# Two-layer trunk: latent attention with Fourier mixing, spatial gating, gated feed-forward blocks

A Trainium2 kernel in Tile, and a series of changes to it. Each change is traced through the code, then its result is given.

`even_front` projects the input, normalises the latents, runs the Fourier branch and the attention heads, and leaves twelve pages in DRAM tiles `mix`; `out_proj` and `ffn` then accumulate into `self.acc`, and `odd_front`, `odd_out` and a second `ffn` form the second layer. The operands of `mm3` are each split into a high and a low float32r part, and `mm3` sums three TensorE products in PSUM. Weight units are loaded into `raw`, split by ScalarE and VectorE (or GpSimd) into `whi` and `wlo` slots, and dealt to the pools `wts` and `wtx` in the order of `self.wcycle`. Pools are stacked from the left or the right side of SBUF and closed by exit stacks or, for `vt` and `xT3`, by `__exit__` calls; a pool opened with `reuse_waits="tile"` waits for the earlier tiles in its bytes. Waits between engines and for slots are derived from the tile accesses in the order in which the code makes them.

## The inputs

The reference program's inputs, by name, type and shape:

~~~text
x: float32 [1, 1024, 1024]
even_w_in: float32 [1, 1024, 1216]
even_q_norm: float32 [1, 384]
even_w_uq: float32 [1, 384, 1536]
even_kv_norm: float32 [1, 256]
even_w_uk: float32 [1, 256, 1024]
even_w_uv: float32 [1, 256, 1024]
even_w_out: float32 [1, 1536, 1024]
odd_w_in: float32 [1, 1024, 4096]
odd_sgu_norm_g: float32 [1, 2048]
odd_sgu_norm_b: float32 [1, 2048]
odd_w_spatial: float32 [1, 8, 128, 128]
odd_b_spatial: float32 [1, 8, 128]
odd_w_out: float32 [1, 2048, 1024]
mix_ln_g: float32 [2, 1024]
mix_ln_b: float32 [2, 1024]
ffn_w_gate: float32 [2, 1024, 2816]
ffn_w_up: float32 [2, 1024, 2816]
ffn_w_down: float32 [2, 2816, 1024]
ffn_ln_g: float32 [2, 1024]
ffn_ln_b: float32 [2, 1024]
~~~

## The kernel

This version passes the check below.

~~~python
import math
from contextlib import ExitStack
import numpy as np
import concourse.bass as bass
import concourse.tile as tile
from concourse import mybir
from concourse.masks import make_identity
F32 = mybir.dt.float32
F32R = mybir.dt.float32r
AF = mybir.ActivationFunctionType
ALU = mybir.AluOpType
AX = mybir.AxisListType
P = 128
D = 1024
S = 1024
NT = S // P
HEADS = 8
QL = 384
KVL = 256
NOPE = 128
ROPE = 64
FG = 4
FD = 128
DFF = 2816
SGU = 2048
ALPHA = 4.0 ** 0.25
LN_EPS = 1e-5
RMS_EPS = 1e-6
QUICK = 6
LAG = 3
SCALE = (NOPE + ROPE) ** -0.5
def tables():
    inv = np.float32(1.0) / (np.float32(10000.0) ** (np.arange(0, ROPE, 2, dtype=np.float32) / np.float32(ROPE)))
    ang = np.arange(S, dtype=np.float32)[:, None] * inv.astype(np.float32)[None, :]
    c, s = np.cos(ang).T, np.sin(ang).T
    rope_c = np.concatenate([c, c, c, c], 0).astype(np.float32)
    rope_s = np.concatenate([-s, s, -s, s], 0).astype(np.float32)
    n = np.arange(FD, dtype=np.int64)
    a = 2.0 * np.pi * ((n[:, None] * n[None, :]) % FD) / FD
    norm = 1.0 / math.sqrt(float(S) * FD)
    cos, sin = np.cos(a) * norm, np.sin(a) * norm
    chan = np.concatenate([cos[:, :65], cos[:, :1], sin[:, :64], sin[:, :2]], 1).astype(np.float32)
    m = np.arange(S // 2, dtype=np.int64)
    b = 2.0 * np.pi * ((m[:, None] * m[None, :]) % S) / S
    seq = np.concatenate([np.cos(b), np.sin(b)], 0).astype(np.float32)
    seq = seq.reshape(4, 2, P, 512).transpose(0, 2, 1, 3)
    alt = np.where(np.arange(512) % 2 == 0, 1.0, -1.0).astype(np.float32)
    altc = np.repeat(alt[:P, None], 2, axis=1)
    return {
        "t_rope_c": np.ascontiguousarray(rope_c),
        "t_rope_s": np.ascontiguousarray(rope_s),
        "t_chan": np.ascontiguousarray(chan),
        "t_seq": np.ascontiguousarray(seq),
        "t_alt": np.ascontiguousarray(alt[None, :]),
        "t_altc": np.ascontiguousarray(altc),
    }
def layouts(i):
    c = np.ascontiguousarray
    f = {n: np.asarray(v) for n, v in i.items()}
    x = f["x"][0]
    def cols(w, width=P, kn=8):
        k, n = w.shape
        w = w.reshape(k // (kn * P), kn, P, n // width, width).transpose(3, 0, 2, 1, 4)
        return c(w.reshape(-1, P, kn * width))
    w_in = f["even_w_in"][0]
    kr = w_in[:, QL + KVL:QL + KVL + ROPE]
    w_in = np.concatenate([w_in[:, QL:QL + KVL], kr, kr, w_in[:, :QL], w_in[:, QL + KVL + ROPE:]], 1)
    uq = f["even_w_uq"][0].reshape(3, P, HEADS // 2, 2, NOPE + ROPE)
    rope = uq[..., NOPE:].transpose(2, 1, 0, 3, 4).reshape(HEADS // 2, P, 384)
    nope = uq[..., :NOPE].transpose(2, 1, 0, 3, 4).reshape(HEADS // 2, P, 768)
    uk = f["even_w_uk"][0].reshape(2, P, HEADS // 2, 256)
    uv = f["even_w_uv"][0].reshape(2, P, HEADS // 2, 256)
    o_in = f["odd_w_in"][0]
    low, high = np.arange(64), np.concatenate([[64], np.arange(127, 64, -1)])
    rows = [np.arange(HEADS * P)] + [HEADS * P + (2 * p + g) * FD + m for p in range(2) for m in (low, high) for g in range(2)]
    rows = np.concatenate(rows)
    return {
        "x": c(x),
        "xT": c(x.reshape(2, 512, 4, 2, P).transpose(0, 2, 4, 3, 1).reshape(2, 4, P, 1024)),
        "w_in": cols(w_in),
        "g_q": c(f["even_q_norm"][0].reshape(3, P).T),
        "g_kv": c(f["even_kv_norm"][0].reshape(2, P).T),
        "w_uqr": c(rope),
        "w_uqn": c(nope),
        "w_ukv": c(np.concatenate([uk, uv], 3).transpose(2, 1, 0, 3).reshape(HEADS // 2, P, 1024)),
        "w_out": c(f["even_w_out"][0][rows].reshape(12, P, D)),
        "o_u": cols(o_in[:, :SGU]),
        "o_v": cols(o_in[:, SGU:], 256, 4),
        "o_g": c(f["odd_sgu_norm_g"][0]),
        "o_b": c(f["odd_sgu_norm_b"][0]),
        "o_ws": c(f["odd_w_spatial"][0].transpose(2, 0, 1).reshape(P, 8 * P)),
        "o_bs": c(f["odd_b_spatial"][0].reshape(8 * P)),
        "o_out": c(f["odd_w_out"][0].reshape(16, P, D)),
        "ln_g": c(np.stack([f["mix_ln_g"], f["ffn_ln_g"]], 1)),
        "ln_b": c(np.stack([f["mix_ln_b"], f["ffn_ln_b"]], 1)),
        "w_gate": np.stack([cols(w) for w in f["ffn_w_gate"]]),
        "w_up": np.stack([cols(w) for w in f["ffn_w_up"]]),
        "w_down": c(f["ffn_w_down"].reshape(2, 22, P, D)),
    }
class Trunk:
    def __init__(self, tc, aps, out, dump=None, upto=99):
        self.tc, self.nc, self.a, self.out = tc, tc.nc, aps, out
        self.dump, self.upto = dump or {}, upto
        self.uid = 0
    def name(self, s):
        self.uid += 1
        return f"{s}{self.uid}"
    def pool(self, name, side, bufs=1):
        return self.tc.tile_pool(name=self.name(name), bufs=bufs, side=side, reuse_waits="tile")
    def sub(self, out, a, b):
        self.nc.vector.tensor_tensor(out, a, b, op=ALU.subtract)
    def split(self, hi, lo, src, eng=None):
        self.nc.scalar.copy(hi, src)
        (eng or self.nc.vector).tensor_tensor(lo, src, hi.bitcast(F32), op=ALU.subtract)
    def mm3(self, ps, l, r, start, stop):
        (lh, ll), (rh, rl) = l, r
        mm = self.nc.tensor.matmul
        mm(ps, lh, rh, start=start, stop=False)
        mm(ps, lh, rl, start=False, stop=False)
        mm(ps, ll, rh, start=False, stop=stop)
    def mm_bank(self, shape=(P, 512)):
        return self.ps.tile(list(shape), F32, tag="mm", name=self.name("mm"), bufs=4)
    def s_bank(self, shape=(P, 2, 512)):
        return self.ps.tile(list(shape), F32, tag="S", name=self.name("S"), bufs=2)
    def raw(self, src):
        nraw, _, width = self.wbufs
        r = self.wp.tile([P, width], F32, tag="raw", name=self.name("raw"), bufs=nraw)
        r = r[:, :src.shape[1]]
        self.last_x = self.nc.sync.dma_start(r, src).ins
        return r
    def unit(self, src, kn=None, eng=None):
        r = self.raw(src)
        n = src.shape[1]
        hi, lo = (t[:, :n] for t in self.wpair())
        self.split(hi, lo, r, eng)
        if kn is None:
            return hi, lo
        return tuple(t.rearrange("p (k c) -> p k c", k=kn) for t in (hi, lo))
    def open_weights(self, es, raw, split, width=1024):
        self.wp = es.enter_context(self.pool("wts", "left"))
        self.wbufs = raw, split, width
        self.wcycle, self.wcount = [(self.wp, split)], 0
    def more_weights(self, es, side, n):
        b = (self.wp, self.wbufs[1])
        x = (es.enter_context(self.pool("wtx", side)), n)
        self.wcycle, self.wcount = ([b, b, x] if n == 2 else [b, b, b, b, x]), 0
        self.wlast = [x] * n + [b] * 4
    def last_weights(self):
        self.wcycle, self.wcount = self.wlast, 0
    def less_weights(self):
        self.wcycle, self.wcount = [(self.wp, self.wbufs[1])], 0
    def wpair(self):
        pool, bufs = self.wcycle[self.wcount % len(self.wcycle)]
        self.wcount += 1
        return tuple(pool.tile([P, 1024], F32R, tag=t, name=self.name(t), bufs=bufs) for t in ("whi", "wlo"))
    def to_xT(self, src, t, xT, small=False):
        nc = self.nc
        hi, lo = xT[t // 4]
        c = slice((t % 4) * P, (t % 4 + 1) * P)
        n = 4 if small else 8
        for k0 in range(0, 8, n):
            ps = self.mm_bank((P, 4, P)) if small else self.s_bank((P, 8, P))
            for k in range(n):
                nc.tensor.transpose(ps[:, k, :], src[:, (k0 + k) * P:(k0 + k + 1) * P], self.ident)
            self.split(hi[:, k0:k0 + n, c], lo[:, k0:k0 + n, c], ps)
    def xT_tiles(self, pool):
        return [tuple(pool.tile([P, 8, 512], F32R, tag=f"x{h}{b}", name=self.name("xT")) for h in "hl") for b in range(2)]
    def projT(self, ps, u, xT, tb, off=0, kn=8, width=P):
        hi, lo = u
        xh, xl = xT[tb]
        for k in range(kn):
            c = slice(off, off + width)
            self.mm3(ps, (hi[:, k, c], lo[:, k, c]), (xh[:, k, :], xl[:, k, :]), k == 0, k == kn - 1)
    def dstep(self, pages, units, first, end=None):
        nc = self.nc
        n = len(pages)
        for t in range(NT):
            for c in range(2):
                ps = self.mm_bank()
                tc_, cc = slice(t * P, (t + 1) * P), slice(c * 512, (c + 1) * 512)
                for i, ((ph, pl), (wh, wl)) in enumerate(zip(pages, units)):
                    self.mm3(ps, (ph[:, tc_], pl[:, tc_]), (wh[:, cc], wl[:, cc]), i == 0, i == n - 1)
                if first:
                    nc.vector.scalar_tensor_tensor(self.acc[t][:, cc], self.acc[t][:, cc], ALPHA, ps, ALU.mult, ALU.add)
                else:
                    nc.vector.tensor_tensor(self.acc[t][:, cc], self.acc[t][:, cc], ps, op=ALU.add)
            if end is None:
                continue
            gb, xT, store, ahead = end
            self.ln_tile(self.acc[t], gb, t, xT is None)
            if store is not None:
                store(t)
            if t == 3 and ahead is not None:
                self.ahead = ahead()
            if xT is not None and t >= LAG:
                self.to_xT(self.acc[t - LAG], t - LAG, xT)
        if end is not None and end[1] is not None:
            self.pending = [lambda t=t: self.to_xT(self.acc[t], t, end[1], True) for t in range(NT - LAG, NT)]
    def pend(self):
        if self.pending:
            self.pending.pop(0)()
    def load_gb(self, pool, layer, i):
        g, b = self.a["ln_g"][layer, i], self.a["ln_b"][layer, i]
        gt = pool.tile([P, D], F32, tag="g", name=self.name("g"))
        bt = pool.tile([P, D], F32, tag="b", name=self.name("b"))
        self.nc.sync.dma_start(gt, g.partition_broadcast(P))
        self.nc.sync.dma_start(bt, b.partition_broadcast(P))
        return gt, bt
    def rstd_of(self, out, var, eps, mul=None):
        nc = self.nc
        n = out.shape[1]
        if mul is None:
            nc.vector.tensor_scalar(out, var, eps, None, op0=ALU.add)
        else:
            nc.vector.tensor_scalar(out, var, mul, eps, op0=ALU.mult, op1=ALU.add)
        nc.gpsimd.tensor_tensor(out, out, self.mhalf[:, :n], op=ALU.pow)
    def ln_tile(self, x, gb, t, final):
        nc = self.nc
        st = self.small.tile([P, 2, 6], F32, tag="st", name=self.name("st"))
        mv = self.small.tile([P, 2], F32, tag="mv", name=self.name("mv"))
        rs = self.small.tile([P, 1], F32, tag="rs", name=self.name("rs"))
        for c in range(2):
            nc.vector.bn_stats(st[:, c, :], x[:, c * 512:(c + 1) * 512])
        nc.vector.bn_aggr(mv, st)
        self.rstd_of(rs, mv[:, 1:2], LN_EPS)
        if final or t >= QUICK:
            n = 512 if final and t == NT - 1 else D
            for c in range(0, D, n):
                c = slice(c, c + n)
                nc.vector.scalar_tensor_tensor(x[:, c], x[:, c], mv[:, 0:1], gb[0][:, c], ALU.subtract, ALU.mult)
                nc.vector.scalar_tensor_tensor(x[:, c], x[:, c], rs, gb[1][:, c], ALU.mult, ALU.add)
                if final:
                    nc.sync.dma_start(self.out[0, t * P:(t + 1) * P, c], x[:, c])
            return
        nm = self.small.tile([P, 1], F32, tag="lm", name=self.name("lm"))
        nc.vector.tensor_scalar(nm, mv[:, 0:1], rs, -1.0, op0=ALU.mult, op1=ALU.mult)
        nc.scalar.activation(x, x, AF.Identity, bias=nm, scale=rs)
        nc.vector.tensor_tensor(x, x, gb[0], op=ALU.mult)
        nc.gpsimd.tensor_tensor(x, x, gb[1], op=ALU.add)
    def run(self):
        tc, nc, a = self.tc, self.nc, self.a
        with ExitStack() as top:
            self.ps = top.enter_context(tc.tile_pool(name="psum", bufs=2, space=bass.MemoryType.PSUM))
            dr = top.enter_context(tc.tile_pool(name="dram", bufs=1, space=bass.MemoryType.DRAM))
            cp = top.enter_context(self.pool("const", "left"))
            self.open_weights(top, 3, 4)
            self.small = top.enter_context(self.pool("small", "left", bufs=4))
            self.ident = cp.tile([P, P], F32, name="ident")
            make_identity(nc, self.ident)
            self.ones = cp.tile([P, P], F32, name="ones")
            nc.vector.memset(self.ones, 1.0)
            nc.scalar.copy(self.small.tile([P, 1], F32, tag="nm", name="warm"), self.ones[:, 0:1])
            self.mhalf = cp.tile([P, 8], F32, name="mhalf")
            nc.vector.memset(self.mhalf, -0.5)
            mix = [dr.tile([P, S], F32, name=f"mix{i}") for i in range(12)]
            xs = [dr.tile([P, D], F32, name=f"xs{i}") for i in range(NT)]
            self.pending, self.ahead = [], None
            self.even_front(mix)
            if self.upto <= 1:
                return
            with ExitStack() as e1:
                xp = e1.enter_context(self.pool("xT1", "right"))
                late = ExitStack()
                with ExitStack() as e2:
                    self.more_weights(e2, "left", 2)
                    self.mlp_pools(e2, "left", late, "right")
                    xT = self.out_proj(mix, xp)
                    xT2 = self.xT_tiles(xp)
                    store = lambda t: nc.gpsimd.dma_start(xs[t], self.acc[t])
                    self.ffn(0, xT, xT2, store, lambda: [self.unit(a["o_v"][i], 4, nc.gpsimd) for i in range(2)])
                self.less_weights()
                vt = self.pool("vt", "left")
                tpages = self.odd_front(xT2, vt.__enter__(), late)
            with ExitStack() as e2:
                self.more_weights(e2, "right", 1)
                self.mlp_pools(e2, "right", e2, "right")
                for t in range(NT):
                    nc.gpsimd.dma_start(self.acc[t], xs[t])
                self.odd_out(tpages, vt)
                self.ffn(1, self.xT3, None, None, None)
                self.xp3.__exit__(None, None, None)
    def dump_tiles(self, name, tiles):
        if name in self.dump:
            for i, t in enumerate(tiles):
                self.nc.sync.dma_start(self.dump[name][i * P:(i + 1) * P, :], t)
    def mlp_pools(self, es, side, late, late_side):
        ap = es.enter_context(self.pool("acc", side))
        self.hp = es.enter_context(self.pool("h", side, bufs=4))
        lp = late.enter_context(self.pool("acl", late_side))
        self.acc = [(ap if t < NT - LAG else lp).tile([P, D], F32, name=self.name("acc")) for t in range(NT)]
        self.gbp = es.enter_context(self.pool("gb", side))
        self.tp = es.enter_context(self.pool("mt", side, bufs=2))
    def hpair(self):
        return tuple(self.hp.tile([P, S], F32R, tag=t, name=self.name(t)) for t in ("hhi", "hlo"))
    def even_front(self, mix):
        nc, a = self.nc, self.a
        col = lambda i: self.unit(a["w_in"][i], 8)
        with ExitStack() as keep:
            cn = keep.enter_context(self.pool("cn", "left"))
            rc = cn.tile([P, S], F32, name="rope_c")
            rs = cn.tile([P, S], F32, name="rope_s")
            pair = lambda n: (cn.tile([P, S], F32R, name=n + "h"), cn.tile([P, S], F32R, name=n + "l"))
            cq = [pair(f"cq{i}") for i in range(3)]
            ckv = [pair(f"ckv{i}") for i in range(2)]
            kr = pair("kr")
            gq = cn.tile([P, 3], F32, name="gq")
            gkv = cn.tile([P, 2], F32, name="gkv")
            with ExitStack() as fs:
                fp = fs.enter_context(self.pool("fefo", "left"))
                fe = [fp.tile([P, 512], F32, name=f"fe{i}") for i in range(FG)]
                fo = [fp.tile([P, 512], F32, name=f"fo{i}") for i in range(FG)]
                f512 = fp.tile([P, FG], F32, name="f512")
                chan = fp.tile([P, 2, 66], F32, name="chan")
                with ExitStack() as es:
                    xp = es.enter_context(self.pool("xT0", "right"))
                    xT = self.xT_tiles(xp)
                    rp = es.enter_context(self.pool("craw", "right"))
                    craw = lambda: rp.tile([P, S], F32, tag="craw", name=self.name("craw"), bufs=3)
                    def load_x(tb, kc):
                        r = self.raw(a["xT"][tb, kc]) if tb else craw()
                        if tb == 0:
                            nc.sync.dma_start(r, a["xT"][tb, kc])
                        r = r.rearrange("p (k c) -> p k c", k=2)
                        hi, lo = xT[tb]
                        k = slice(kc * 2, kc * 2 + 2)
                        self.split(hi[:, k, :], lo[:, k, :], r)
                    first = [self.wpair()]
                    r0 = self.wp.tile([P, 1024], F32, tag="raw", name=self.name("raw"), bufs=3)
                    r1 = self.wp.tile([P, 1024], F32, tag="raw", name=self.name("raw"), bufs=3)
                    for h in range(2):
                        c = slice(h * 512, h * 512 + 512)
                        nc.sync.dma_start(r0[:, c], a["w_in"][0][:, c])
                        nc.sync.dma_start(r1[:, c], a["xT"][0, 0][:, c])
                        self.split(first[0][0][:, c], first[0][1][:, c], r0[:, c])
                        self.split(xT[0][0][:, h, :], xT[0][1][:, h, :], r1[:, c])
                    first[0] = tuple(t.rearrange("p (k c) -> p k c", k=8) for t in first[0])
                    load_x(0, 1)
                    first.append(col(1))
                    load_x(0, 2)
                    load_x(0, 3)
                    first.append(col(2))
                    nc.gpsimd.dma_start(gq, a["g_q"])
                    nc.gpsimd.dma_start(gkv, a["g_kv"])
                    nc.vector.tensor_scalar(gq, gq, SCALE, None, op0=ALU.mult)
                    kvr = [craw(), craw()]
                    for tb in range(2):
                        c = slice(tb * 512, (tb + 1) * 512)
                        pss = [self.mm_bank() for _ in first]
                        for k in range(8):
                            if tb == 1 and k % 2 == 0:
                                load_x(1, k // 2)
                            xh, xl = xT[tb]
                            for ps, (hi, lo) in zip(pss, first):
                                self.mm3(ps, (hi[:, k, :], lo[:, k, :]), (xh[:, k, :], xl[:, k, :]), k == 0, k == 7)
                        for i in range(2):
                            nc.scalar.copy(kvr[i][:, c], pss[i])
                        if tb == 0:
                            kr0 = self.rotate_a(rp, pss[2])
                            continue
                        with self.tc.issue_after(self.last_x):
                            nc.sync.dma_start(rc, a["t_rope_c"])
                            nc.sync.dma_start(rs, a["t_rope_s"])
                            nc.sync.dma_start(chan, a["t_chan"].rearrange("p (b c) -> p b c", b=2))
                        c0 = slice(0, 512)
                        rr = self.rotate_b(kr0, rc[:, c0], rs[:, c0])
                        self.split(kr[0][:, c0], kr[1][:, c0], rr)
                        rr = self.rotate(rp, pss[2], rc[:, c], rs[:, c])
                        self.split(kr[0][:, c], kr[1][:, c], rr)
                    def fold(g, between=None):
                        u = col(6 + g)
                        up = rp.tile([P, 512], F32, tag="fr", name=self.name("fr"), bufs=2)
                        ps0, ps1 = self.mm_bank(), self.mm_bank()
                        self.projT(ps0, u, xT, 0)
                        if between is not None:
                            next(between)
                        self.projT(ps1, u, xT, 1)
                        nc.scalar.copy(up, ps1)
                        rev = up[:, 511:0:-1]
                        nc.vector.tensor_tensor(fe[g][:, 1:512], ps0[:, 1:512], rev, op=ALU.add)
                        nc.vector.tensor_tensor(fo[g][:, 1:512], ps0[:, 1:512], rev, op=ALU.subtract)
                        nc.vector.tensor_copy(fe[g][:, 0:1], ps0[:, 0:1])
                        nc.vector.memset(fo[g][:, 0:1], 0.0)
                        nc.vector.tensor_copy(f512[:, g:g + 1], up[:, 0:1])
                    qr = []
                    def q_latent(i):
                        u = col(3 + i)
                        qr.append(craw())
                        for tb in range(2):
                            ps = self.mm_bank()
                            self.projT(ps, u, xT, tb)
                            nc.scalar.copy(qr[i][:, tb * 512:(tb + 1) * 512], ps)
                    kv = self.rms(kvr, gkv, ckv, rp)
                    next(kv)
                    fold(0, kv)
                    next(kv)
                    q_latent(0)
                    next(kv)
                    q_latent(1)
                    q_latent(2)
                    qn = self.rms(qr, gq, cq, rp)
                    next(qn)
                    fold(1, qn)
                    next(qn)
                    fold(2)
                    next(qn)
                    fold(3)
                self.fourier(fe, fo, f512, chan, mix)
            self.attention(cq, ckv, kr, rc, rs, mix)
    def rotate_a(self, pool, ps):
        nc = self.nc
        t = pool.tile([P, 512], F32, tag="rt", name=self.name("rt"))
        w = pool.tile([P, 512], F32, tag="rw", name=self.name("rw"))
        nc.scalar.copy(t, ps)
        for b in range(4):
            nc.sync.dma_start(w[b * 32:(b + 1) * 32, :], t[(b ^ 1) * 32:((b ^ 1) + 1) * 32, :])
        return t, w
    def rotate_b(self, tw, c, s):
        nc = self.nc
        t, w = tw
        nc.vector.tensor_tensor(t, t, c, op=ALU.mult)
        nc.gpsimd.tensor_tensor(w, w, s, op=ALU.mult)
        nc.vector.tensor_tensor(t, t, w, op=ALU.add)
        return t
    def rotate(self, pool, ps, c, s):
        return self.rotate_b(self.rotate_a(pool, ps), c, s)
    def rms(self, craw, gain, dst, rp):
        nc, n = self.nc, len(craw)
        ms = self.mm_bank((P, NT, 2))
        for tb in range(2):
            c = slice(tb * 512, (tb + 1) * 512)
            sq = [rp.tile([P, 512], F32, tag="sq", name=self.name("sq"), bufs=2) for _ in range(2)]
            for i in range(n):
                nc.scalar.square(sq[min(i, 1)], craw[i][:, c])
                if i > 0:
                    nc.vector.tensor_tensor(sq[0], sq[0], sq[1], op=ALU.add)
            yield
            for t in range(4):
                nc.tensor.matmul(ms[:, tb * 4 + t, :], sq[0][:, t * P:(t + 1) * P], self.ones[:, :2], start=True, stop=True)
        msb = self.small.tile([P, NT], F32, tag="ms", name=self.name("msb"))
        self.rstd_of(msb, ms[:, :, 0], RMS_EPS, mul=1.0 / (n * P))
        dgs = [rp.tile([P, 4, P], F32, tag=t, name=self.name("dg")) for t in ("rt", "rw")]
        for t in range(NT):
            nc.vector.tensor_scalar(dgs[t // 4][:, t % 4, :], self.ident, msb[:, t:t + 1], None, op0=ALU.mult)
        yield
        for tb in range(2):
            c = slice(tb * 512, (tb + 1) * 512)
            ps = self.mm_bank()
            nc.tensor.matmul(ps, self.ones, dgs[tb].rearrange("p t c -> p (t c)"), start=True, stop=True)
            for i in range(n):
                nc.vector.scalar_tensor_tensor(craw[i][:, c], craw[i][:, c], gain[:, i:i + 1], ps, ALU.mult, ALU.mult)
                self.split(dst[i][0][:, c], dst[i][1][:, c], craw[i][:, c])
        yield
    def fourier(self, fe, fo, f512, chan, mix):
        nc, a = self.nc, self.a
        H = FD // 2
        with ExitStack() as es:
            gp = es.enter_context(self.pool("gf", "right"))
            T = lambda shape, dt, name: gp.tile(shape, dt, name=self.name(name))
            pair = lambda shape, name: (T(shape, F32R, name + "h"), T(shape, F32R, name + "l"))
            g = [pair([P, 4, FG * H], "g"), pair([P, 4, FG * H], "g")]
            gm = pair([P, 4, FG], "gm")
            alt_f, alt = T([1, 512], F32, "altf"), T([1, 512], F32R, "alt")
            altc_f, altc = T([P, 2], F32, "altcf"), T([P, 2], F32R, "altc")
            one = T([1, 2], F32R, "one")
            nc.gpsimd.dma_start(alt_f, a["t_alt"])
            nc.gpsimd.dma_start(altc_f, a["t_altc"])
            nc.vector.tensor_copy(alt, alt_f)
            nc.vector.tensor_copy(altc, altc_f)
            nc.vector.tensor_copy(one, self.ones[0:1, 0:2])
            gst, gstm = pair([1, FG * H], "gst"), pair([1, FG], "gstm")
            for k, src in ((0, fe), (1, fo)):
                for gr in range(FG):
                    ps = self.mm_bank((P, 4, 66))
                    for st in range(4):
                        nc.tensor.matmul(ps[:, st, :], src[gr][:, st * P:(st + 1) * P], chan[:, k, :], start=True, stop=True)
                    c = slice(gr * H, (gr + 1) * H)
                    self.split(g[k][0][:, :, c], g[k][1][:, :, c], ps[:, :, 0:H])
                    if k == 0:
                        c = slice(gr, gr + 1)
                        self.split(gm[0][:, :, c], gm[1][:, :, c], ps[:, :, H:H + 1])
            ps = self.mm_bank((P, FG, 66))
            for gr in range(FG):
                nc.tensor.matmul(ps[0:1, gr, :], f512[:, gr:gr + 1], chan[:, 0, :], start=True, stop=True)
            v = lambda t: t.rearrange("p (g m) -> p g m", g=FG)
            self.split(v(gst[0]), v(gst[1]), ps[0:1, :, 0:H])
            self.split(gstm[0].unsqueeze(2), gstm[1].unsqueeze(2), ps[0:1, :, H:H + 1])
            mm = nc.tensor.matmul
            asb = [T([P, 512], F32, "asb") for _ in range(2)]
            accs = []
            for k in range(2):
                bank = self.s_bank()
                if k == 0:
                    am = self.mm_bank((FG, 512))
                for h in range(2):
                    u = self.unit(a["t_seq"][k * 2 + h].rearrange("p k c -> p (k c)"), 2)
                    for s2 in range(2):
                        st = h * 2 + s2
                        r = (u[0][:, s2, :], u[1][:, s2, :])
                        for i in range(2):
                            c = slice(i * P, (i + 1) * P)
                            self.mm3(bank[:, i, :], (g[k][0][:, st, c], g[k][1][:, st, c]), r, st == 0, k == 1 and st == 3)
                        if k == 0:
                            self.mm3(am, (gm[0][:, st, :], gm[1][:, st, :]), r, st == 0, False)
                if k == 0:
                    for x in range(2):
                        for i in range(2):
                            mm(bank[:, i, :], gst[x][:, i * P:(i + 1) * P], alt, start=False, stop=x == 1)
                        mm(am, gstm[x], alt, start=False, stop=x == 1)
                    for i in range(2):
                        nc.scalar.copy(asb[i], bank[:, i, :])
            pr = self.mm_bank((2, FG * H))
            pm = self.mm_bank((FG, 2))
            for st in range(4):
                for x in range(2):
                    mm(pr, altc, g[0][x][:, st, :], start=st == 0 and x == 0, stop=False)
                    mm(pm, gm[x][:, st, :], altc, start=st == 0 and x == 0, stop=False)
            for x in range(2):
                mm(pr, one, gst[x], start=False, stop=x == 1)
                mm(pm, gstm[x], one, start=False, stop=x == 1)
            yrow = T([1, FG * H], F32, "yrow")
            nc.scalar.copy(yrow, pr[0:1, :])
            pc = self.mm_bank((P, 2, 2))
            for i in range(2):
                mm(pc[:, i, :], yrow[:, i * P:(i + 1) * P], self.ones[0:1, 0:2], start=True, stop=True)
            ym = T([FG, S], F32, "ym")
            nc.scalar.copy(ym[:, 0:512], am)
            nc.vector.tensor_copy(ym[:, 1023:512:-1], ym[:, 1:512])
            nc.vector.tensor_copy(ym[:, 512:513], pm[:, 0:1])
            for i in range(2):
                for j in range(2):
                    y = gp.tile([P, S], F32, tag="yT", name=self.name("yT"), bufs=3)
                    ops = (ALU.subtract, ALU.add) if j == 0 else (ALU.add, ALU.subtract)
                    nc.vector.tensor_tensor(y[:, 0:512], asb[i], bank[:, i, :], op=ops[0])
                    nc.vector.tensor_tensor(y[:, 1023:512:-1], asb[i][:, 1:512], bank[:, i, 1:512], op=ops[1])
                    nc.vector.tensor_copy(y[:, 512:513], pc[:, i, 0:1])
                    page = mix[8 + 2 * i + j]
                    if j == 0:
                        nc.sync.dma_start(page, y)
                    else:
                        for x in range(2):
                            nc.sync.dma_start(page[x * H + 1:(x + 1) * H, :], y[x * H + 1:(x + 1) * H, :])
                            nc.sync.dma_start(page[x * H:x * H + 1, :], ym[2 * i + x:2 * i + x + 1, :])
    def attention(self, cq, ckv, kr, rc, rs, mix):
        nc, a = self.nc, self.a
        with ExitStack() as es:
            ap = es.enter_context(self.pool("attn", "right"))
            T = lambda shape, dt, tag, bufs=1: ap.tile(shape, dt, tag=tag, name=self.name(tag), bufs=bufs)
            st = {}
            def weights(hp):
                st[hp] = {"ur": self.unit(a["w_uqr"][hp], 3), "un": self.unit(a["w_uqn"][hp], 3), "ukv": self.unit(a["w_ukv"][hp], 2)}
            def up(ps, u, n, c, src, tb):
                s = slice(tb * 512, (tb + 1) * 512)
                for k in range(n):
                    self.mm3(ps, (u[0][:, k, c], u[1][:, k, c]), (src[k][0][:, s], src[k][1][:, s]), k == 0, k == n - 1)
            def rope(hp, tb):
                d = st[hp]
                if tb == 0:
                    d["qs"] = [T([P, S], F32R, "qs", 3) for h in range(2)]
                s = slice(tb * 512, (tb + 1) * 512)
                ps = self.mm_bank()
                up(ps, d["ur"], 3, slice(0, P), cq, tb)
                d["rot"] = self.rotate_a(ap, ps)
            def rope2(hp, tb):
                d = st[hp]
                s = slice(tb * 512, (tb + 1) * 512)
                rr = self.rotate_b(d["rot"], rc[:, s], rs[:, s])
                lo = d["rot"][1]
                for h in range(2):
                    p = slice(h * 64, (h + 1) * 64)
                    qs = d["qs"][h]
                    self.split(qs[p, s], lo[p, :], rr[p, :])
                    o = slice((1 - h) * 64, (2 - h) * 64)
                    nc.sync.dma_start(qs.bitcast(F32)[o, s], lo[p, :])
            def qk(hp, h, which, tb):
                d = st[hp]
                if tb == 0:
                    d[which, h] = tuple(T([P, S], F32R, f"{which}{x}{h}") for x in "hl")
                s = slice(tb * 512, (tb + 1) * 512)
                c = slice(h * P, (h + 1) * P)
                ps = self.mm_bank()
                if which == "q":
                    up(ps, d["un"], 3, c, cq, tb)
                else:
                    up(ps, d["ukv"], 2, c, ckv, tb)
                self.split(d[which, h][0][:, s], d[which, h][1][:, s], ps)
            def val(hp, t2):
                d = st[hp]
                if t2 == 0:
                    d["v"] = [tuple(T([P, NT, P], F32R, f"v{x}", 3) for x in "hl") for h in range(2)]
                ps = self.mm_bank((P, 2, 256))
                u = d["ukv"]
                for i in range(2):
                    s = slice((t2 * 2 + i) * P, (t2 * 2 + i + 1) * P)
                    for k in range(2):
                        self.mm3(ps[:, i, :], (ckv[k][0][:, s], ckv[k][1][:, s]), (u[0][:, k, 256:512], u[1][:, k, 256:512]), k == 0, k == 1)
                for h in range(2):
                    vh, vl = d["v"][h]
                    tt = slice(t2 * 2, t2 * 2 + 2)
                    self.split(vh[:, tt, :], vl[:, tt, :], ps[:, :, h * P:(h + 1) * P])
            def scores(hp, h, qt):
                d = st[hp]
                s = slice(qt * P, (qt + 1) * P)
                sc = self.s_bank()
                q, kk, qs = d["q", h], d["k", h], d["qs"][h]
                passes = [(q[0], kk[0]), (q[0], kk[1]), (q[1], kk[0]), (qs, kr[0]), (qs, kr[1])]
                for kb in range(2):
                    for i, (l, r) in enumerate(passes):
                        nc.tensor.matmul(sc[:, kb, :], l[:, s], r[:, kb * 512:(kb + 1) * 512], start=i == 0, stop=i == 4)
                nm = self.small.tile([P, 1], F32, tag="nm", name=self.name("nm"))
                den = self.small.tile([P, 1], F32, tag="den", name=self.name("den"))
                nc.vector.tensor_reduce(nm, sc, axis=AX.XY, op=ALU.max, negate=True)
                p = T([P, S], F32, "p", 2)
                nc.scalar.activation(p, sc.rearrange("p a b -> p (a b)"), AF.Exp, bias=nm, accum_out=den)
                nc.vector.reciprocal(den, den)
                nc.vector.tensor_scalar(p, p, den, None, op0=ALU.mult)
                d["p", h, qt] = p
            def turn(hp, h, qt):
                d = st[hp]
                if qt % 2 == 0:
                    d["pt"] = [tuple(T([P, 4, 256], F32R, f"pt{x}", 3) for x in "hl") for half in range(2)]
                p, pt = d.pop(("p", h, qt)), d["pt"]
                for half in range(2):
                    ps = self.mm_bank((P, 4, P))
                    for k in range(4):
                        kt = half * 4 + k
                        nc.tensor.transpose(ps[:, k, :], p[:, kt * P:(kt + 1) * P], self.ident)
                    o = slice((qt % 2) * P, (qt % 2 + 1) * P)
                    self.split(pt[half][0][:, :, o], pt[half][1][:, :, o], ps)
                if qt % 2 == 1:
                    d["ptr", h, qt // 2] = pt
            def pv(hp, h, qb):
                d = st[hp]
                page, pt = T([P, 256], F32, "page"), d.pop(("ptr", h, qb))
                ps = self.mm_bank((P, 256))
                vh, vl = d["v"][h]
                for kt in range(NT):
                    ph, pl = (t[:, kt % 4, :] for t in pt[kt // 4])
                    self.mm3(ps, (vh[:, kt, :], vl[:, kt, :]), (ph, pl), kt == 0, kt == NT - 1)
                nc.scalar.copy(page, ps)
                nc.sync.dma_start(mix[hp * 2 + h][:, qb * 256:(qb + 1) * 256], page)
            def front(hp):
                qks = [lambda tb=tb, w=w: qk(hp, 0, w, tb) for w in "qk" for tb in range(2)]
                return [lambda: rope(hp, 0), qks[0], lambda: rope2(hp, 0), lambda: rope(hp, 1), qks[1], lambda: rope2(hp, 1), qks[2], qks[3]] + [lambda t=t: val(hp, t) for t in range(4)]
            def back(hp):
                return [lambda tb=tb, w=w: qk(hp, 1, w, tb) for w in "qk" for tb in range(2)]
            items = [(hp, h, qt) for hp in range(HEADS // 2) for h in range(2) for qt in range(NT)]
            weights(0)
            for f in front(0):
                f()
            side = []
            for i in range(len(items) + 3):
                if i == len(items) - 5:
                    self.ahead = [(self.unit(a["w_out"][k]), self.unit(mix[k])) for k in (8, 9)]
                if i < len(items):
                    hp, h, qt = items[i]
                    if qt == 0 and h == 0:
                        side += back(hp)
                    if qt == 0 and h == 1 and hp + 1 < HEADS // 2:
                        weights(hp + 1)
                        side += front(hp + 1)
                    scores(hp, h, qt)
                    left = max(1, NT - 1 - qt)
                    for _ in range(-(-len(side) // left)):
                        side.pop(0)()
                if 1 <= i <= len(items):
                    turn(*items[i - 1])
                if i >= 3 and (i - 3) % 2 == 1:
                    hp, h, qt = items[i - 3]
                    pv(hp, h, qt // 2)
        self.dump_dram("mix", mix)
    def dump_dram(self, name, tiles):
        if name in self.dump:
            for i, t in enumerate(tiles):
                self.nc.sync.dma_start(self.dump[name][i * P:(i + 1) * P, :], t)
    def out_proj(self, mix, xp):
        nc, a = self.nc, self.a
        load = lambda ts: [nc.sync.dma_start(self.acc[t], a["x"][t * P:(t + 1) * P, :]) for t in ts]
        xT = self.xT_tiles(xp)
        order = [8, 9, 10, 11, 0, 1, 2, 3, 4, 5, 6, 7]
        groups = [order[i:i + 2] for i in range(0, 8, 2)] + [order[8:]]
        def operands(gi):
            ops = []
            for k in groups[gi]:
                if self.ahead:
                    ops.append(self.ahead.pop(0))
                    continue
                u, r, h = self.unit(a["w_out"][k]), self.raw(mix[k]), self.hpair()
                self.split(h[0], h[1], r)
                ops.append((u, h))
            return ops
        load(range(4))
        ops = operands(0)
        for gi in range(len(groups)):
            if gi < 2:
                nxt = operands(gi + 1)
            if gi == 0:
                load(range(4, NT))
            if gi == 2:
                gb = self.load_gb(self.gbp, 0, 0)
            if gi >= 2:
                ops = operands(gi) if gi > 2 else ops
            end = (gb, xT, None, lambda: self.first_units(0, 2)) if gi == len(groups) - 1 else None
            self.dstep([o[1] for o in ops], [o[0] for o in ops], gi == 0, end)
            ops = nxt
        self.dump_tiles("x0", self.acc)
        return xT
    def first_units(self, layer, n):
        return [self.unit(self.a[w][layer, 0], 8, self.nc.gpsimd) for w in ("w_gate", "w_up")[:n]]
    def ffn(self, layer, xT, xT_next, store, ahead):
        nc, a = self.nc, self.a
        wg, wu, wd = a["w_gate"][layer], a["w_up"][layer], a["w_down"][layer]
        gb = self.load_gb(self.gbp, layer, 1)
        pages = {}
        def gate_up(js):
            us = []
            for j in js:
                pages[j] = self.hpair()
                for w in (wg, wu):
                    if self.ahead:
                        us.append(self.ahead.pop(0))
                    else:
                        us.append(self.unit(w[j], 8, nc.gpsimd if self.pending else None))
            for tb in range(2):
                for i, j in enumerate(js):
                    ps = self.s_bank()
                    self.projT(ps[:, 0, :], us[2 * i], xT, tb)
                    self.pend()
                    self.projT(ps[:, 1, :], us[2 * i + 1], xT, tb)
                    self.pend()
                    c = slice(tb * 512, (tb + 1) * 512)
                    sg = self.tp.tile([P, 512], F32, tag="sg", name=self.name("sg"))
                    nc.scalar.activation(sg, ps[:, 0, :], AF.Silu)
                    nc.vector.tensor_tensor(sg, sg, ps[:, 1, :], op=ALU.mult)
                    self.split(pages[j][0][:, c], pages[j][1][:, c], sg)
        nj = DFF // P
        groups = [(j, j + 1) for j in range(0, nj - 4, 2)] + [tuple(range(nj - 4, nj))]
        gate_up((0, 1))
        done = 2
        for gi, js in enumerate(groups):
            while done < min(nj, js[-1] + 2):
                gate_up((done,))
                done += 1
            if gi == len(groups) - 1:
                self.last_weights()
            units = [self.unit(wd[j]) for j in js]
            end = (gb, xT_next, store, ahead) if gi == len(groups) - 1 else None
            self.dstep([pages[j] for j in js], units, gi == 0, end)
    def odd_front(self, xT, vp, late):
        nc, a = self.nc, self.a
        with ExitStack() as es:
            sp = es.enter_context(self.pool("stat", "left"))
            T = lambda shape, dt, tag, bufs=1: sp.tile(shape, dt, tag=tag, name=self.name(tag), bufs=bufs)
            V = lambda: vp.tile([P, 2048], F32, tag="vt", name=self.name("vt"), bufs=9)
            st = T([P, NT, 8, 6], F32, "st")
            vs, units = [], {}
            def v_tiles(g, ts):
                if g not in units:
                    units[g] = self.ahead or [self.unit(a["o_v"][g * 2 + i], 4, nc.gpsimd if g == 1 else None) for i in range(2)]
                    self.ahead = None
                    vs.append(V().rearrange("p (n c) -> p n c", n=NT))
                for t in ts:
                    ps = self.mm_bank((P, 256))
                    xh, xl = xT[t // 4]
                    s = slice((t % 4) * P, (t % 4 + 1) * P)
                    for k in range(8):
                        wh, wl = units[g][k // 4]
                        self.mm3(ps, (xh[:, k, s], xl[:, k, s]), (wh[:, k % 4, :], wl[:, k % 4, :]), k == 0, k == 7)
                    nc.scalar.activation(vs[g][:, t, :], ps, AF.Gelu)
                    nc.vector.bn_stats(st[:, t, g, :], vs[g][:, t, :])
            v_tiles(0, (0, 1))
            self.pend()
            v_tiles(0, (2, 3))
            self.pend()
            v_tiles(1, (0, 1))
            self.pend()
            v_tiles(1, (2, 3))
            v_tiles(0, range(4, 8))
            v_tiles(1, range(4, 8))
            late.close()
            for g in range(2, 8):
                v_tiles(g, range(NT))
            op = es.enter_context(self.pool("odd", "left"))
            T = lambda shape, dt, tag, bufs=1: op.tile(shape, dt, tag=tag, name=self.name(tag), bufs=bufs)
            bs = T([P, 8, P], F32, "bs")
            nc.gpsimd.dma_start(bs, a["o_bs"].rearrange("(g p) -> g p", g=8).partition_broadcast(P))
            wsT = T([P, 8, P], F32, "wsT")
            nc.gpsimd.dma_start(wsT.rearrange("p g q -> p (g q)"), a["o_ws"])
            mv = T([P, NT, 2], F32, "mv")
            rstd = T([P, NT], F32, "rstd")
            for t in range(NT):
                nc.vector.bn_aggr(mv[:, t, :], st[:, t].rearrange("p g s -> p (g s)"))
            self.rstd_of(rstd, mv[:, :, 1], LN_EPS)
            tpages = []
            for g in range(8):
                gs = T([P, 256], F32, "gs", 2)
                bb = T([P, 256], F32, "bb", 2)
                c = slice(g * 256, (g + 1) * 256)
                nc.sync.dma_start(gs, a["o_g"][c].partition_broadcast(P))
                nc.sync.dma_start(bb, a["o_b"][c].partition_broadcast(P))
                for t in range(NT):
                    nc.vector.scalar_tensor_tensor(vs[g][:, t, :], vs[g][:, t, :], mv[:, t, 0:1], gs, ALU.subtract, ALU.mult)
                    nc.vector.scalar_tensor_tensor(vs[g][:, t, :], vs[g][:, t, :], rstd[:, t:t + 1], bb, ALU.mult, ALU.add)
                tpage = V().rearrange("p (j s) -> p j s", j=2)
                tpages.append(tpage)
                for jj in range(2):
                    j = g * 2 + jj
                    u = self.unit(a["o_u"][j], 8)
                    for tb in range(2):
                        ps = self.mm_bank()
                        self.projT(ps, u, xT, tb)
                        ut = T([P, 512], F32, "ut", 2)
                        nc.scalar.activation(ut, ps, AF.Gelu)
                        ss = self.mm_bank((P, 4, P))
                        for n in range(4):
                            nc.tensor.matmul(ss[:, n, :], vs[g][:, tb * 4 + n, jj * P:(jj + 1) * P], wsT[:, g, :], start=True, stop=True)
                        sb = T([P, 4, P], F32, "sb", 2)
                        nc.vector.tensor_tensor(sb, ss, bs[:, g, :].unsqueeze(1).broadcast_to([P, 4, P]), op=ALU.add)
                        nc.gpsimd.tensor_tensor(tpage[:, jj, tb * 512:(tb + 1) * 512], sb.rearrange("p n c -> p (n c)"), ut, op=ALU.mult)
        return tpages
    def odd_out(self, tpages, vt):
        nc, a = self.nc, self.a
        gb = self.load_gb(self.gbp, 1, 0)
        groups = [(j, j + 1) for j in range(0, 12, 2)] + [(12, 13, 14, 15)]
        for gi, js in enumerate(groups):
            pages, units = [], []
            for j in js:
                units.append(self.unit(a["o_out"][j]))
                h = self.hpair()
                self.split(h[0], h[1], tpages[j // 2][:, j % 2, :])
                pages.append(h)
            end = None
            if gi == len(groups) - 1:
                vt.__exit__(None, None, None)
                self.xp3 = self.pool("xT3", "left")
                self.xT3 = self.xT_tiles(self.xp3.__enter__())
                end = (gb, self.xT3, None, lambda: self.first_units(1, 1))
            self.dstep(pages, units, gi == 0, end)
def trunk(tc, aps, out, dump=None, upto=99):
    Trunk(tc, aps, out, dump, upto).run()
def kernel(**inputs):
    import concourse.bacc as bacc
    from concourse.bass_utils import run_bass_kernel_spmd
    nc = bacc.Bacc("TRN2", target_bir_lowering=False, num_devices=1)
    arrays = {**layouts(inputs), **tables()}
    aps = {n: nc.dram_tensor(n, v.shape, mybir.dt.from_np(v.dtype), kind="ExternalInput").ap() for n, v in arrays.items()}
    out = nc.dram_tensor("out", (1, S, D), F32, kind="ExternalOutput").ap()
    with tile.TileContext(nc) as tc:
        trunk(tc, aps, out)
    r = run_bass_kernel_spmd(nc, [arrays], core_ids=[0])
    return r.results[0]["out"]
~~~

## The check

Each version is built for the chip and then run in the instruction-level simulator with its race detector on. The run must end, and the outputs must be finite and agree with the reference within bounds. A version can fail by a data race (a PSUM bank conflict among them), a semaphore race, a deadlock, NaN or inf, wrong values, a read of memory that it has not written, or a refusal by the build. The simulator fills memory that was never written with NaN and refuses most reads of bytes that still belong to an earlier tile. Tile gives a tile its slot at its first write; tiles of one tag take their slots in the order in which the code first writes them, while other ready work may be reordered; a deadlock over slots is found when the kernel is built.

## Change 1, to the kernel above

~~~diff
--- before.py
+++ after.py
@@ -284,8 +284,8 @@
             for i, t in enumerate(tiles):
                 self.nc.sync.dma_start(self.dump[name][i * P:(i + 1) * P, :], t)
     def mlp_pools(self, es, side, late, late_side):
+        self.hp = es.enter_context(self.pool("h", side, bufs=4))
         ap = es.enter_context(self.pool("acc", side))
-        self.hp = es.enter_context(self.pool("h", side, bufs=4))
         lp = late.enter_context(self.pool("acl", late_side))
         self.acc = [(ap if t < NT - LAG else lp).tile([P, D], F32, name=self.name("acc")) for t in range(NT)]
         self.gbp = es.enter_context(self.pool("gb", side))
@@ -428,7 +428,7 @@
         ms = self.mm_bank((P, NT, 2))
         for tb in range(2):
             c = slice(tb * 512, (tb + 1) * 512)
-            sq = [rp.tile([P, 512], F32, tag="sq", name=self.name("sq"), bufs=2) for _ in range(2)]
+            sq = [rp.tile([P, 512], F32, tag=t, name=self.name("sq")) for t in ("rt", "rw")]
             for i in range(n):
                 nc.scalar.square(sq[min(i, 1)], craw[i][:, c])
                 if i > 0:
@@ -674,34 +674,27 @@
                 self.nc.sync.dma_start(self.dump[name][i * P:(i + 1) * P, :], t)
     def out_proj(self, mix, xp):
         nc, a = self.nc, self.a
-        load = lambda ts: [nc.sync.dma_start(self.acc[t], a["x"][t * P:(t + 1) * P, :]) for t in ts]
+        for t in range(NT):
+            nc.gpsimd.dma_start(self.acc[t], a["x"][t * P:(t + 1) * P, :])
+        gb = self.load_gb(self.gbp, 0, 0)
         xT = self.xT_tiles(xp)
         order = [8, 9, 10, 11, 0, 1, 2, 3, 4, 5, 6, 7]
         groups = [order[i:i + 2] for i in range(0, 8, 2)] + [order[8:]]
-        def operands(gi):
-            ops = []
-            for k in groups[gi]:
+        for gi, ks in enumerate(groups):
+            pages, units = [], []
+            for k in ks:
                 if self.ahead:
-                    ops.append(self.ahead.pop(0))
+                    u, h = self.ahead.pop(0)
+                    units.append(u)
+                    pages.append(h)
                     continue
-                u, r, h = self.unit(a["w_out"][k]), self.raw(mix[k]), self.hpair()
+                units.append(self.unit(a["w_out"][k]))
+                r = self.raw(mix[k])
+                h = self.hpair()
                 self.split(h[0], h[1], r)
-                ops.append((u, h))
-            return ops
-        load(range(4))
-        ops = operands(0)
-        for gi in range(len(groups)):
-            if gi < 2:
-                nxt = operands(gi + 1)
-            if gi == 0:
-                load(range(4, NT))
-            if gi == 2:
-                gb = self.load_gb(self.gbp, 0, 0)
-            if gi >= 2:
-                ops = operands(gi) if gi > 2 else ops
+                pages.append(h)
             end = (gb, xT, None, lambda: self.first_units(0, 2)) if gi == len(groups) - 1 else None
-            self.dstep([o[1] for o in ops], [o[0] for o in ops], gi == 0, end)
-            ops = nxt
+            self.dstep(pages, units, gi == 0, end)
         self.dump_tiles("x0", self.acc)
         return xT
     def first_units(self, layer, n):
@@ -740,8 +733,6 @@
             while done < min(nj, js[-1] + 2):
                 gate_up((done,))
                 done += 1
-            if gi == len(groups) - 1:
-                self.last_weights()
             units = [self.unit(wd[j]) for j in js]
             end = (gb, xT_next, store, ahead) if gi == len(groups) - 1 else None
             self.dstep([pages[j] for j in js], units, gi == 0, end)
~~~

The change opens h before acc, puts sq under tags rt and rw, simplifies out_proj to load acc and gb first and fetch operands per group, and drops last_weights from ffn. Two things are to be checked: whether the o_v units made ahead lie in a pool still open when odd_front reads them, and whether each rt and rw slot is free before sq and dgs write it.

`more_weights` sets `wcycle` to `[b, b, x]` and `wcount` to 0. Two `w_out` units are popped, so `out_proj` makes 10, `first_units` 2, `gate_up` 42 and `w_down` 22: 76. The `o_v` units take counts 76 and 77, remainders 1 and 2, so the second lies in `wtx`, which closes with `e2` before `odd_front` reads it.

`vt` starts where `wtx` started; its first 8 KiB slot covers both slots of one tag of `wtx`, `whi` if that tag is laid out first, and so a tile of either unit there. The first Gelu into `vs[0]` waits there for the second `o_v` unit, whose last readers are the matmuls of `v_tiles(0, range(4, 8))`. Those need `mm` banks. Token tiles 0 to 3 hold all four, each until its Gelu, and the second `self.pend()` already queues for one. Behind them the first `o_v` unit, group 1's two and group 2's first hold all four `whi` slots of `wts`.

Each `rt` and `rw` tile is last read before the code writes the next, so those slots are free in turn. The circle is Gelu, `vt` slot, matmuls, banks, Gelu.

Verdict: it deadlocks.

Result: the version deadlocked.

~~~text
DeadlockException: Deadlock detected!
Tile whi1683_11196 (needed by I-11198, InstTensorCopy from kernel.py::113) is waiting for a slot of tag 'whi' of pool 'wts2' (bufs=4); all of that tag's slots are held by whi1614_10460, whi1659_10838, whi1662_10844, whi1680_11190.
Tile raw1709_11646 (needed by I-11647, InstDMACopy from kernel.py::129) is waiting for a slot of tag 'raw' of pool 'wts2' (bufs=3); all of that tag's slots are held by raw1682_11194, raw1694_11417, raw1697_11423.
Tile mm1656_10822 (needed by I-10823, InstMatmult from kernel.py::164) is waiting for a slot of tag 'mm' of pool 'psum' (bufs=4); all of that tag's slots are held by mm1650_10700, mm1651_10727, mm1654_10768, mm1655_10795.
If the tiles on a line above must be live at the same time, raise bufs= for their tag or give some of them another tag.
[cut]
~~~

## Change 2, to the kernel above

~~~diff
--- before.py
+++ after.py
@@ -284,8 +284,8 @@
             for i, t in enumerate(tiles):
                 self.nc.sync.dma_start(self.dump[name][i * P:(i + 1) * P, :], t)
     def mlp_pools(self, es, side, late, late_side):
+        self.hp = es.enter_context(self.pool("h", side, bufs=4))
         ap = es.enter_context(self.pool("acc", side))
-        self.hp = es.enter_context(self.pool("h", side, bufs=4))
         lp = late.enter_context(self.pool("acl", late_side))
         self.acc = [(ap if t < NT - LAG else lp).tile([P, D], F32, name=self.name("acc")) for t in range(NT)]
         self.gbp = es.enter_context(self.pool("gb", side))
@@ -428,7 +428,7 @@
         ms = self.mm_bank((P, NT, 2))
         for tb in range(2):
             c = slice(tb * 512, (tb + 1) * 512)
-            sq = [rp.tile([P, 512], F32, tag="sq", name=self.name("sq"), bufs=2) for _ in range(2)]
+            sq = [rp.tile([P, 512], F32, tag=t, name=self.name("sq")) for t in ("rt", "rw")]
             for i in range(n):
                 nc.scalar.square(sq[min(i, 1)], craw[i][:, c])
                 if i > 0:
@@ -674,34 +674,27 @@
                 self.nc.sync.dma_start(self.dump[name][i * P:(i + 1) * P, :], t)
     def out_proj(self, mix, xp):
         nc, a = self.nc, self.a
-        load = lambda ts: [nc.sync.dma_start(self.acc[t], a["x"][t * P:(t + 1) * P, :]) for t in ts]
+        for t in range(NT):
+            nc.gpsimd.dma_start(self.acc[t], a["x"][t * P:(t + 1) * P, :])
+        gb = self.load_gb(self.gbp, 0, 0)
         xT = self.xT_tiles(xp)
         order = [8, 9, 10, 11, 0, 1, 2, 3, 4, 5, 6, 7]
         groups = [order[i:i + 2] for i in range(0, 8, 2)] + [order[8:]]
-        def operands(gi):
-            ops = []
-            for k in groups[gi]:
+        for gi, ks in enumerate(groups):
+            pages, units = [], []
+            for k in ks:
                 if self.ahead:
-                    ops.append(self.ahead.pop(0))
+                    u, h = self.ahead.pop(0)
+                    units.append(u)
+                    pages.append(h)
                     continue
-                u, r, h = self.unit(a["w_out"][k]), self.raw(mix[k]), self.hpair()
+                units.append(self.unit(a["w_out"][k]))
+                r = self.raw(mix[k])
+                h = self.hpair()
                 self.split(h[0], h[1], r)
-                ops.append((u, h))
-            return ops
-        load(range(4))
-        ops = operands(0)
-        for gi in range(len(groups)):
-            if gi < 2:
-                nxt = operands(gi + 1)
-            if gi == 0:
-                load(range(4, NT))
-            if gi == 2:
-                gb = self.load_gb(self.gbp, 0, 0)
-            if gi >= 2:
-                ops = operands(gi) if gi > 2 else ops
+                pages.append(h)
             end = (gb, xT, None, lambda: self.first_units(0, 2)) if gi == len(groups) - 1 else None
-            self.dstep([o[1] for o in ops], [o[0] for o in ops], gi == 0, end)
-            ops = nxt
+            self.dstep(pages, units, gi == 0, end)
         self.dump_tiles("x0", self.acc)
         return xT
     def first_units(self, layer, n):
~~~

The change opens h before acc, puts the rms squares under tags rt and rw, and rewrites out_proj to load acc through the gpsimd queue and gb up front and fetch operands per group. Two things are to be checked: whether rotate, sq and dgs can share the single rt and rw slots in order, and whether whi, wlo and hpair slots suffice for each out_proj group plus first_units.

`craw` is opened with one buffer, so `rt` and `rw` have one 2 KiB slot each, the size of an `sq` and of a `dgs` tile. In code order the writers are `rotate_a` for block 0, `rotate` for block 1, then two `sq` pairs and one `dgs` pair for `kv`, and the same for `qn`. `self.split` reads each rotation before the next is written, a block's four `ms` matmuls stand before the next squares, and the `ones` matmuls read `dgs` before `qn` starts. Every wait points backwards.

Group 0 pops four `wts` slots and frees them in its `dstep`. The other ten `w_out` units take counts 0 to 9 of `[b, b, x]`. The last group holds 6, 7 and 9 in `wts` and 8 in `wtx`; `first_units` adds 10 and 11, one in each: four of four and two of two. Its four pages fill the four `hpair` slots after the preceding group's release. `last_weights` then deals x, x, b, b to the last four `w_down` units and b, b to `o_v`, so both `o_v` units outlive `wtx`.

Verdict: it passes the check.

Result: the version passed the check.

## Change 3, on top of change 2

~~~diff
--- before.py
+++ after.py
@@ -284,8 +284,8 @@
             for i, t in enumerate(tiles):
                 self.nc.sync.dma_start(self.dump[name][i * P:(i + 1) * P, :], t)
     def mlp_pools(self, es, side, late, late_side):
+        ap = es.enter_context(self.pool("acc", side))
         self.hp = es.enter_context(self.pool("h", side, bufs=4))
-        ap = es.enter_context(self.pool("acc", side))
         lp = late.enter_context(self.pool("acl", late_side))
         self.acc = [(ap if t < NT - LAG else lp).tile([P, D], F32, name=self.name("acc")) for t in range(NT)]
         self.gbp = es.enter_context(self.pool("gb", side))
@@ -428,7 +428,7 @@
         ms = self.mm_bank((P, NT, 2))
         for tb in range(2):
             c = slice(tb * 512, (tb + 1) * 512)
-            sq = [rp.tile([P, 512], F32, tag=t, name=self.name("sq")) for t in ("rt", "rw")]
+            sq = [rp.tile([P, 512], F32, tag="sq", name=self.name("sq"), bufs=2) for _ in range(2)]
             for i in range(n):
                 nc.scalar.square(sq[min(i, 1)], craw[i][:, c])
                 if i > 0:
@@ -683,11 +683,6 @@
         for gi, ks in enumerate(groups):
             pages, units = [], []
             for k in ks:
-                if self.ahead:
-                    u, h = self.ahead.pop(0)
-                    units.append(u)
-                    pages.append(h)
-                    continue
                 units.append(self.unit(a["w_out"][k]))
                 r = self.raw(mix[k])
                 h = self.hpair()
@@ -733,8 +728,6 @@
             while done < min(nj, js[-1] + 2):
                 gate_up((done,))
                 done += 1
-            if gi == len(groups) - 1:
-                self.last_weights()
             units = [self.unit(wd[j]) for j in js]
             end = (gb, xT_next, store, ahead) if gi == len(groups) - 1 else None
             self.dstep([pages[j] for j in js], units, gi == 0, end)
~~~

The change restores the acc-before-h order and the sq tag, makes out_proj build every operand itself instead of popping self.ahead, and drops the last_weights call in ffn. Two things are to be checked: whether the wcycle count puts both o_v units made ahead in wts rather than wtx, which closes with e2, and whether the self.ahead pairs from attention can go unread without holding slots.

`wcount` starts at 0 with `[b, b, x]`. `out_proj` now makes 12 `w_out` units, `first_units` 2, `gate_up` 42 and `w_down` 22: counts 0 to 77. The `o_v` units take 78 and 79, remainders 0 and 1, so both lie in `wts`, which is open until `top` closes. The last `w_down` units use `wtx` for 74 and 77 and `wts` for 75 and 76; with `o_v` that is four `wts` slots of four and two `wtx` slots of two. The last `out_proj` group takes 8 to 11 and `first_units` 12 and 13, which is again four in `wts` and two in `wtx`. `vt`, which takes over the bytes of `wtx`, waits there only for units last read by the final `dstep` of `ffn` or earlier, ahead of `odd_front`.

The pairs from attention are four units. Their only accessors are the copy and the subtract in `self.split`, and a tile is released after all its accessors, so each frees its slot once written and split. The list itself is replaced by `self.ahead = ahead()` at `t == 3` of the last `dstep` in `out_proj`, before `gate_up` pops from it. `ffn` therefore gets gate and up weights, and no stale tuple is read.

Verdict: it passes the check.

Result: the version passed the check.

## Change 4, on top of change 3

~~~diff
--- before.py
+++ after.py
@@ -258,6 +258,8 @@
             self.even_front(mix)
             if self.upto <= 1:
                 return
+            self.open_weights(top, 3, 4)
+            self.open_weights(top, 3, 4)
             with ExitStack() as e1:
                 xp = e1.enter_context(self.pool("xT1", "right"))
                 late = ExitStack()
@@ -284,8 +286,8 @@
             for i, t in enumerate(tiles):
                 self.nc.sync.dma_start(self.dump[name][i * P:(i + 1) * P, :], t)
     def mlp_pools(self, es, side, late, late_side):
+        self.hp = es.enter_context(self.pool("h", side, bufs=4))
         ap = es.enter_context(self.pool("acc", side))
-        self.hp = es.enter_context(self.pool("h", side, bufs=4))
         lp = late.enter_context(self.pool("acl", late_side))
         self.acc = [(ap if t < NT - LAG else lp).tile([P, D], F32, name=self.name("acc")) for t in range(NT)]
         self.gbp = es.enter_context(self.pool("gb", side))
@@ -296,6 +298,7 @@
         nc, a = self.nc, self.a
         col = lambda i: self.unit(a["w_in"][i], 8)
         with ExitStack() as keep:
+            self.open_weights(keep, 3, 3)
             cn = keep.enter_context(self.pool("cn", "left"))
             rc = cn.tile([P, S], F32, name="rope_c")
             rs = cn.tile([P, S], F32, name="rope_s")
@@ -366,13 +369,11 @@
                         self.split(kr[0][:, c0], kr[1][:, c0], rr)
                         rr = self.rotate(rp, pss[2], rc[:, c], rs[:, c])
                         self.split(kr[0][:, c], kr[1][:, c], rr)
-                    def fold(g, between=None):
+                    def fold(g):
                         u = col(6 + g)
                         up = rp.tile([P, 512], F32, tag="fr", name=self.name("fr"), bufs=2)
                         ps0, ps1 = self.mm_bank(), self.mm_bank()
                         self.projT(ps0, u, xT, 0)
-                        if between is not None:
-                            next(between)
                         self.projT(ps1, u, xT, 1)
                         nc.scalar.copy(up, ps1)
                         rev = up[:, 511:0:-1]
@@ -391,7 +392,7 @@
                             nc.scalar.copy(qr[i][:, tb * 512:(tb + 1) * 512], ps)
                     kv = self.rms(kvr, gkv, ckv, rp)
                     next(kv)
-                    fold(0, kv)
+                    fold(0)
                     next(kv)
                     q_latent(0)
                     next(kv)
@@ -399,7 +400,7 @@
                     q_latent(2)
                     qn = self.rms(qr, gq, cq, rp)
                     next(qn)
-                    fold(1, qn)
+                    fold(1)
                     next(qn)
                     fold(2)
                     next(qn)
@@ -417,7 +418,7 @@
     def rotate_b(self, tw, c, s):
         nc = self.nc
         t, w = tw
-        nc.vector.tensor_tensor(t, t, c, op=ALU.mult)
+        nc.gpsimd.tensor_tensor(t, t, c, op=ALU.mult)
         nc.gpsimd.tensor_tensor(w, w, s, op=ALU.mult)
         nc.vector.tensor_tensor(t, t, w, op=ALU.add)
         return t
@@ -425,17 +426,15 @@
         return self.rotate_b(self.rotate_a(pool, ps), c, s)
     def rms(self, craw, gain, dst, rp):
         nc, n = self.nc, len(craw)
+        sq = [rp.tile([P, S], F32, tag="sq", name=self.name("sq"), bufs=2) for i in range(2)]
+        for i in range(n):
+            nc.scalar.square(sq[min(i, 1)], craw[i])
+            if i > 0:
+                nc.gpsimd.tensor_tensor(sq[0], sq[0], sq[1], op=ALU.add)
+        yield
         ms = self.mm_bank((P, NT, 2))
-        for tb in range(2):
-            c = slice(tb * 512, (tb + 1) * 512)
-            sq = [rp.tile([P, 512], F32, tag="sq", name=self.name("sq"), bufs=2) for _ in range(2)]
-            for i in range(n):
-                nc.scalar.square(sq[min(i, 1)], craw[i][:, c])
-                if i > 0:
-                    nc.vector.tensor_tensor(sq[0], sq[0], sq[1], op=ALU.add)
-            yield
-            for t in range(4):
-                nc.tensor.matmul(ms[:, tb * 4 + t, :], sq[0][:, t * P:(t + 1) * P], self.ones[:, :2], start=True, stop=True)
+        for t in range(NT):
+            nc.tensor.matmul(ms[:, t, :], sq[0][:, t * P:(t + 1) * P], self.ones[:, :2], start=True, stop=True)
         msb = self.small.tile([P, NT], F32, tag="ms", name=self.name("msb"))
         self.rstd_of(msb, ms[:, :, 0], RMS_EPS, mul=1.0 / (n * P))
         dgs = [rp.tile([P, 4, P], F32, tag=t, name=self.name("dg")) for t in ("rt", "rw")]
@@ -564,13 +563,13 @@
                 d = st[hp]
                 s = slice(tb * 512, (tb + 1) * 512)
                 rr = self.rotate_b(d["rot"], rc[:, s], rs[:, s])
-                lo = d["rot"][1]
+                lo = T([P, 512], F32R, "rl")
                 for h in range(2):
                     p = slice(h * 64, (h + 1) * 64)
                     qs = d["qs"][h]
                     self.split(qs[p, s], lo[p, :], rr[p, :])
                     o = slice((1 - h) * 64, (2 - h) * 64)
-                    nc.sync.dma_start(qs.bitcast(F32)[o, s], lo[p, :])
+                    nc.sync.dma_start(qs.bitcast(F32)[o, s], lo.bitcast(F32)[p, :])
             def qk(hp, h, which, tb):
                 d = st[hp]
                 if tb == 0:
@@ -630,14 +629,17 @@
                     d["ptr", h, qt // 2] = pt
             def pv(hp, h, qb):
                 d = st[hp]
-                page, pt = T([P, 256], F32, "page"), d.pop(("ptr", h, qb))
+                if qb % 2 == 0:
+                    d["page", h] = T([P, 512], F32, "page")
+                page, pt = d["page", h], d.pop(("ptr", h, qb))
                 ps = self.mm_bank((P, 256))
                 vh, vl = d["v"][h]
                 for kt in range(NT):
                     ph, pl = (t[:, kt % 4, :] for t in pt[kt // 4])
                     self.mm3(ps, (vh[:, kt, :], vl[:, kt, :]), (ph, pl), kt == 0, kt == NT - 1)
-                nc.scalar.copy(page, ps)
-                nc.sync.dma_start(mix[hp * 2 + h][:, qb * 256:(qb + 1) * 256], page)
+                nc.scalar.copy(page[:, (qb % 2) * 256:(qb % 2 + 1) * 256], ps)
+                if qb % 2 == 1:
+                    nc.gpsimd.dma_start(mix[hp * 2 + h][:, (qb // 2) * 512:(qb // 2 + 1) * 512], page)
             def front(hp):
                 qks = [lambda tb=tb, w=w: qk(hp, 0, w, tb) for w in "qk" for tb in range(2)]
                 return [lambda: rope(hp, 0), qks[0], lambda: rope2(hp, 0), lambda: rope(hp, 1), qks[1], lambda: rope2(hp, 1), qks[2], qks[3]] + [lambda t=t: val(hp, t) for t in range(4)]
@@ -649,8 +651,6 @@
                 f()
             side = []
             for i in range(len(items) + 3):
-                if i == len(items) - 5:
-                    self.ahead = [(self.unit(a["w_out"][k]), self.unit(mix[k])) for k in (8, 9)]
                 if i < len(items):
                     hp, h, qt = items[i]
                     if qt == 0 and h == 0:
~~~

The change gives even_front its own three-deep wts pool, opens two more afterwards, squares whole rows in rms, adds rl and 512-wide page tiles, moves work to gpsimd and removes attention's prefetch. Two things are to be checked: whether the wts pools that hold tiles fit in SBUF beside the other pools in each phase, and whether three whi/wlo slots cover every unit live at once in even_front.

`even_front` replaces the `wts` pool of `run` before any tile is made in it, and of the two opened afterwards only the second is used. So 36 KiB count under `keep` and 44 later. With `const` and `small` 2, `cn` 56.1, `fefo` 16.6, `xT0` 64 and `craw` 28, the projections take 202.7 KiB of the 208 usable. Attention takes 2 + 36 + 56.1 + 108 = 202, the first trunk phase 2 + 44 + 64 + 16 + 32 + 20 + 12 + 8 + 4 = 202, `odd_front` 204, and the phase of `odd_out` 202.

`first` keeps three units over both token blocks; `fold`, `q_latent` and `t_seq` make one at a time. `weights(hp)` makes three, and `side` is empty by `qt == 6`, so every reader in `front(hp)` and `back(hp)` precedes `weights(hp + 1)`. Three slots suffice.

`rms` yields three times against three `next` calls. The `rl` copy bitcasts both sides to F32, so it is no cast, which the Trainium skill's page "DMA: Bandwidth & Descriptors" allows on the sync queue.

Verdict: it passes the check.

Result: the version passed the check.
